# Two modulated layers of attention, Fourier and pooling mixers with final norm

A Trainium2 kernel in raw Bass, and a series of changes to it. Each change is traced through the code, then its result is given.

The sync queue streams weight units into four `raw` slots. After the first `MOD_UNITS` units, the scalar engine copies each unit into `w_hi`, the vector engine writes the remainder into `w_lo`, and the tensor engine adds three products per tile into PSUM banks over `HALVES` = 8 steps of a group. Beside these groups, gpsimd loads modulation chunks into two `modchunk` slots; the vector engine reduces each with eight `job` calls, and `reduced(cg)` adds four columns to `modv`. Attention, the Fourier mixer, pooling, gates and residuals run in the same group loops, with the residual stream in `main`. Each engine runs its own queue, and counting semaphores such as `lo_ready`, `bank_done`, `acc_step` and `root_spread` order the queues.

## The inputs

The reference program's inputs, by name, type and shape:

~~~text
x: float32 [1, 512, 2048]
c: float32 [1, 2048]
ctx: float32 [1, 256, 2048]
c_ctx: float32 [2048]
l0_norm: float32 [2048]
l0_w_mod: float32 [2048, 6144]
l0_b_mod: float32 [6144]
l0_w_in: float32 [2048, 5120]
l0_sink: float32 [12]
l0_w_f: float32 [4, 128, 128]
l0_w_out: float32 [2048, 2048]
l1_norm: float32 [2048]
l1_w_mod: float32 [2048, 6144]
l1_b_mod: float32 [6144]
l1_w_in: float32 [2048, 4096]
l1_w_grp: float32 [4, 512, 512]
l1_scale: float32 [2048]
l1_w_out: float32 [2048, 2048]
final_norm: float32 [2048]
~~~

## The kernel

This version passes the check below. Parts that the changes do not touch are left out, as marked.

~~~python
from contextlib import ExitStack
import numpy as np
import concourse.bass as bass
from concourse import mybir
P = 128
D = 2048
SEQ = 512
CTX = 256
KT = D // P
GROUP = 4
COLS = GROUP * P
HALVES = KT // 2
HEADS, KV_HEADS = 12, 4
GQA = HEADS // KV_HEADS
BLOCKS = SEQ // P
CTX_TILES = CTX // P
STEPS = BLOCKS * GQA
FG = 4
POOL_WINDOWS = (16, 8, 4, 2)
PAD = 8
WIDE = SEQ + 2 * PAD
SCALE = float(P) ** -0.5
EPS = 1e-6
MASKED = -1.0e30
RAW_SLOTS = 4
def starts(*sizes):
    return np.cumsum((0,) + sizes).tolist()
G_K, G_V, G_F, G_Q, G_Z, G_O, G_U, G_GRP, G_Z1, G_O1, G_END = starts(1, 1, 1, 3, 4, 4, 4, 1, 4, 4)
MODS = 8
MOD_UNITS = MODS * HALVES
MOD_ROUNDS = MOD_UNITS // RAW_SLOTS
B_K, B_V, B_F, B_Q, B_Z, B_O, B_U, B_Z1, B_O1 = starts(1, 1, 1, 3, 4, 4, 4, 4)
LOWER, UPPER = (0, 1, 2, 3), (4, 5, 6, 7)
BANKS = ([LOWER, (6, 7, 4, 5), (2, 3, 0, 1), UPPER, LOWER, UPPER] + [LOWER] * 4 + [UPPER, LOWER] * 8)
POOL_BANKS = (UPPER, LOWER, UPPER, LOWER)
M_V, M_F, M_Q, M_Z, M_O, M_U, M_O1, M_END = starts(1, 1, 3, 4, 4, 1, 2)
H_X, H_MIX0, H_L1, H_MIX1 = starts(2 * KT, KT, KT)
T_MIX0, T_MIX1 = 2 * KT, 3 * KT
EARLY = KT - GROUP
SQ_X, SQ_C, SQ_0, SQ_1 = starts(KT, KT, KT)
SUM_0, SUM_1, SUM_END = starts(2 + KT, 2 + KT - GROUP)
PIECES, PIECES_BEFORE = 8, 3
V_C, V_BM0, V_BMB, V_G0, V_G1, V_GF, V_LS, V_SINK, V_ID, V_END = starts(
    2 * KT, 4 * KT, 4 * KT, KT, KT, KT, KT, HEADS, 2)
ALU = mybir.AluOpType
ACT = mybir.ActivationFunctionType
AX = mybir.AxisListType
F32 = mybir.dt.float32
# ... lines 49 to 51 left out
    def __init__(self, eng, sem):
        self.eng, self.sem, self.base, self.n = eng, sem, 0, 0
    def link(self, ins):
        self.n += 1
        ins.then_inc(self.sem, 1)
        self.eng.wait_ge(self.sem, self.base + self.n)
    def loop(self, i, per, first=0):
        self.before, self.per = self.n, per
        self.base = i * per + -per * first
    def end(self, trips):
        assert self.n == self.before + self.per, (self.n - self.before, self.per)
        self.base, self.n = 0, self.before + self.per * trips
def block_tiles(n):
    return max(n - 1, 0), min(n + 2, BLOCKS)
def score_width(k):
    first, end = block_tiles(k // GQA)
    return (end - first) * P + CTX + 1
UNIT_SLOTS = (2, 4, 6, 8, 10, 12, 13)
QUERY_SLOTS = (1, 4, 7)
JOB_SLOTS = (1, 3, 5, 7, 9, 11, 12, 13)
BANK_STEPS = (2,) * STEPS + (4, 4)
BLOCK_SLOTS = (4, 7, 10, 13)
LATE_POOL_TILES = (0, 1, 2, 3)
MIXER_SLOT, FFT_SLOT = 5, 1
BIAS_BANKS = (0, 4)
HALF = SEQ // 2
EVEN_TILES, ODD_TILES = 3, 2
EVEN_COLS, ODD_COLS = HALF + 1, HALF - 1
TURN_COLS = EVEN_TILES * EVEN_COLS + ODD_TILES * ODD_COLS
def build(nc, weights, modb, cond_in, xT, ctxT, vectors, wf, ident_in, identb_in, masks_in, rope_in, dft_tok_in,
          dft_ch_in, edges_in, outT):
    with ExitStack() as whole:
        def sb(name, shape, dt, scope=whole):
            return scope.enter_context(nc.sbuf_tensor(name, shape, dt))
        def sem(name):
            return whole.enter_context(nc.semaphore(name))
# ... lines 88 to 143 left out
        def kv_part(at, shape):
            n = int(np.prod(shape))
            view = kvmem[:, at:at + n]
            return view if len(shape) == 1 else view.rearrange("p (a b) -> p a b", a=shape[0])
        k_keys, k_values, k_kc, k_vc, k_rope, _ = starts(*[n * KV_HEADS for n in (SEQ, SEQ, CTX, CTX)], 2 * SEQ)
        keys = kv_part(k_keys, [KV_HEADS, SEQ])
        values = kv_part(k_values, [BLOCKS, KV_HEADS * P])
        keys_c = kv_part(k_kc, [KV_HEADS, CTX])
        values_c = kv_part(k_vc, [CTX_TILES, KV_HEADS * P])
        probs_cols = 5 * P + 1
        probs = [kv_part(k_rope, [probs_cols]), tmp[:].rearrange("p a n -> p (a n)")[:, 0:probs_cols]]
        ident = kv_part(k_rope + 5 * P + 2, [P])
        identb = kv_part(k_rope + 6 * P + 2, [P // 2]).bitcast(BF16)
        masks = kv_part(k_rope + 6 * P + 2 + P // 2, [P]).bitcast(BF16).rearrange("p (a n) -> p a n", a=2)
        ctx_t = kv_part(k_keys, [KT, CTX])
        rstd_x = kv_part(k_kc, [SEQ])
        rstd_c = kv_part(k_kc + SEQ, [CTX])
        mod_rows = kvmem[:, k_vc:k_vc + COLS]
        cond_cols = kv_part(k_vc + COLS, [KT, 32])
        ssum = ubuf[:, 0, 0:SEQ]
        ps = whole.enter_context(nc.psum_tensor("ps", [P, 8, 512], F32))
        ps_flat = ps[:].rearrange("p b n -> p (b n)")
        MOD_BANK, TOK_BANK, ROOT_BANKS = 4, 4, (5, 6)
        bias_acc = [ubuf[:, 1, 0:SEQ], ubuf[:, 2, 0:SEQ]]
        zbuf = [ubuf[:, 0, 0:SEQ], ubuf[:, 3, 0:SEQ]]
        row_tanh = modchunk[:].rearrange("p a n -> p (a n)")
        last_squares = [tmp[:, 0, 0:SEQ], tmp[:, 1, 0:SEQ], scratch[:], ubuf[:, 1, 0:SEQ]]
        root_rows, eye = ubuf[:, 2, 0:SEQ], ubuf[:, 3, 0:P]
        def turned_tiles(k, dst):
            tiles, j = score_width(k) // P, k % GQA
            return (dst[:, 0:tiles, j * P:(j + 1) * P],
                    ps_flat[:, 6 * 512:6 * 512 + tiles * P].rearrange("p (t q) -> p t q", q=P))
        S_END = 6 * 512 - 256 + 1
        raw_landed = [sem(f"raw_landed{i}") for i in range(RAW_SLOTS)]
        chunk_landed = [sem(f"chunk_landed{i}") for i in range(2)]
        x_landed = sem("x_landed")
        res_landed = sem("res_landed")
        ctx_landed, vec_landed, rope_landed = sem("ctx_landed"), sem("vec_landed"), sem("rope_landed")
        fft_landed, attn_landed, stored = sem("fft_landed"), sem("attn_landed"), sem("stored")
        ones_ready, own = sem("ones_ready"), sem("own")
        cond_tanh, cond_ready = sem("cond_tanh"), sem("cond_ready")
# ... lines 185 to 202 left out
        exp_done, probs_ready, turned = sem("exp_done"), sem("probs_ready"), sem("turned")
        pt_hi_ready, pt_ready, pv_done, y_done = sem("pt_hi_ready"), sem("pt_ready"), sem("pv_done"), sem("y_done")
        tanh_done = sem("tanh_done")
        ubuf_free = sem("ubuf_free")
        p_hi_ready, p_ready, p_used = sem("p_hi_ready"), sem("p_ready"), sem("p_used")
        grp_free = sem("grp_free")
        gain_ready = sem("gain_ready")
        bias_step, bias_reduced, bias_ready = sem("bias_step"), sem("bias_reduced"), sem("bias_ready")
        z_ready = sem("z_ready")
        tok_summed, tok_ready, root_ready = sem("tok_summed"), sem("tok_ready"), sem("root_ready")
        root_spread, root_copied, eye_landed = sem("root_spread"), sem("root_copied"), sem("eye_landed")
        gained, out_ready, pool_out = sem("gained"), sem("out_ready"), sem("pool_out")
        pool_stored = sem("pool_stored")
        block = whole.enter_context(nc.Block())
        @block.sync
        def _(sp):
            def load(src, slot):
                sp.dma_start(raw[:, slot].rearrange("p a n -> p (a n)"), src).then_inc(raw_landed[slot], 16)
            for j in range(RAW_SLOTS):
                load(weights[j], j)
            with sp.Fori(1, MOD_ROUNDS + 1) as q:
                for j in range(RAW_SLOTS):
                    sp.wait_ge(mod_used, q * RAW_SLOTS + (j + 1 - RAW_SLOTS))
                    load(weights[q * RAW_SLOTS + j], j)
            with sp.Fori(1, G_END * HALVES // RAW_SLOTS) as q:
                for j in range(RAW_SLOTS):
                    sp.wait_ge(lo_ready, q * RAW_SLOTS + (j + 1 - RAW_SLOTS))
                    load(weights[q * RAW_SLOTS + (j + MOD_UNITS)], j)
            for t in range(len(LATE_POOL_TILES), KT):
                sp.wait_ge(out_ready, t + 1 - len(LATE_POOL_TILES))
                sp.dma_start(outT[t], main[:, t]).then_inc(stored, 16)
            sp.wait_ge(stored, 16 * (KT - len(LATE_POOL_TILES)))
        @block.gpsimd
        def _(pool):
            def load(src, slot):
                pool.dma_start(modchunk[:, slot], src).then_inc(chunk_landed[slot], 16)
            pool.dma_start(cond_row[:], cond_in).then_inc(cond_row_landed, 16)
            pool.dma_start(ident, ident_in).then_inc(attn_landed, 16)
            pool.dma_start(identb, identb_in).then_inc(attn_landed, 16)
            pool.dma_start(masks, masks_in).then_inc(attn_landed, 16)
            pool.wait_ge(cond_row_ready, 1)
            pool.wait_ge(mod_used, MOD_UNITS)
            for j in range(2):
                load(modb[j], j)
            with pool.Fori(1, M_END * HALVES // 2) as q:
                for j in range(2):
                    pool.wait_ge(acc_step, q * 2 + (j - 1))
                    load(modb[q * 2 + j], j)
            for k, t in enumerate(LATE_POOL_TILES):
                if k == 0:
                    pool.wait_ge(gained, len(LATE_POOL_TILES))
                    pool.wait_ge(root_copied, 1)
                nc.gpsimd.tensor_tensor(main[:, t], main[:, t], rstd[:], ALU.mult).then_inc(pool_out, 1)
                pool.wait_ge(pool_out, k + 1)
                pool.dma_start(outT[t], main[:, t]).then_inc(pool_stored, 16)
            pool.wait_ge(pool_stored, 16 * len(LATE_POOL_TILES))
        @block.scalar
        def _(act):
            def hi(n, j, grp=0, free=True):
                slot = j % RAW_SLOTS
                act.wait_ge(raw_landed[slot], (n * 2 + (j // RAW_SLOTS + 1 + MOD_ROUNDS)) * 16)
                if grp is None:
                    act.wait_ge(p_used, 2 * (j - 2) + 2)
                elif free and j <= HALVES:
                    act.wait_ge(weights_used, (n - grp) * (HALVES - 1) + (j - 1))
                nc.scalar.copy(w_hi[:, j % 2], raw[:, slot]).then_inc(hi_ready, 1)
            def square(index, x, n):
                if index >= 2:
                    act.wait_ge(sq_summed, index - 1)
                nc.scalar.activation(tmp[:, index % 2, 0:n], x, ACT.Square).then_inc(squared, 1)
            def root(k, dst):
                act.wait_ge(var_ready, k)
                nc.scalar.activation(dst, dst, ACT.Sqrt).then_inc(rstd_ready, 1)
            def split(index, x, dst, bias=None):
                act.wait_ge(tile_ready, index + 1 - (KT if index >= H_L1 else 0))
                if bias is None:
                    ins = nc.scalar.copy(dst, x)
                else:
                    ins = nc.scalar.activation(dst, x, ACT.Identity, bias=bias)
                ins.then_inc(split_hi, 1)
            def group(n, b, evac=None, ctx_banks=None, side=None, grp=0):
                for s in range(HALVES - 1):
                    hi(n, s + 2, grp=grp)
                    if side:
                        side(s)
                if evac:
                    for m in range(GROUP):
                        act.wait_ge(bank_done, b * GROUP + m + 1)
                        nc.scalar.copy(evac(m), ps[:, BANKS[b][m]]).then_inc(bank_free, 1)
                else:
                    act.wait_ge(bank_done, (b + 1) * GROUP)
                if ctx_banks:
                    act.wait_ge(cbank_done, ctx_banks)
                hi(n, HALVES + 1)
# ... lines 297 to 308 left out
            act.wait_ge(sinks_ready, 1)
            nc.scalar.copy(sink_hi[:, :, 0], vec[:, V_SINK:V_ID]).then_inc(sinks_hi_ready, 1)
            def mod_square(cg, s):
                if cg not in range(1, 5):
# ... lines 313 to 322 left out
            for cg in range(MODS):
# ... lines 324 to 326 left out
                if cg:
                    act.wait_ge(rows_turned, cg)
                nc.scalar.copy(mod_rows, ps[:, cg % 2]).then_inc(rows_ready, 1)
            root(1, rstd_x)
            root(2, rstd_c)
# ... lines 332 to 346 left out
            def swap_beside(first, src):
                def side(s):
                    if 1 <= s <= GROUP:
                        k = first + s - 1
                        swap(k, src(s - 1), tmp[:, k % 2, 0:SEQ], k - 1 if k >= 2 else None)
                return side
            def piece(dst, src):
                nc.scalar.activation(dst, src, ACT.Identity).then_inc(piece_hi, 1)
            def keys_and_first_queries(i):
                piece(k_hi[:, 0:SEQ], keys[:, i])
                piece(k_hi[:, SEQ:], keys_c[:, i])
                piece(q_hi[:, 0], main[:, bass.ds(i * GQA + FG, GQA), 0:P])
# ... lines 359 to 363 left out
            def copy_mixers(s):
                if s == MIXER_SLOT:
                    for g in range(FG):
                        act.wait_ge(mixer_done, 2 * (g // 2) + 2)
                        nc.scalar.copy(mixer[:, g], ps[:, 4 + g // 2, (g % 2) * 2 * P:(g % 2 + 1) * 2 * P]
                                       ).then_inc(mixer_ready, 1)
            group(G_F, B_F, lambda m: main[:, m], side=copy_mixers)
            def fourier_beside(s):
# ... lines 372 to 378 left out
                if 0 <= f < FG:
# ... lines 380 to 383 left out
                    nc.scalar.copy(main[:, f, 0:HALF + 1:HALF], out[:, 0:HALF + 1:HALF])
                    nc.scalar.copy(tmp[:, f % 2, 0:ODD_COLS], out[:, EVEN_COLS:]).then_inc(odd_ready, 1)
            group(G_Q, B_Q, lambda m: main[:, GROUP + m], side=fourier_beside)
            group(G_Q + 1, B_Q + 1, lambda m: main[:, 2 * GROUP + m],
                  side=swap_beside(GROUP, lambda m: main[:, GROUP + m]))
            def before_attention(s):
                swap_beside(2 * GROUP, lambda m: main[:, 2 * GROUP + m])(s)
                if s == GROUP + 1:
                    act.wait_ge(roped, 2 * GROUP)
                    keys_and_first_queries(0)
            group(G_Q + 2, B_Q + 2, lambda m: main[:, 3 * GROUP + m], side=before_attention)
            def tanh_bank(b, ready, m):
                act.wait_ge(bank_done, b * GROUP + (m + 1))
                act.wait_ge(tile_ready, ready + (m - 1))
                nc.scalar.activation(tmp[:, m % 2, 0:SEQ], ps[:, m], ACT.Tanh, scale=0.5).then_inc(tanh_done, 1)
            def residual_squares(b, added, t0):
                for m in range(GROUP):
                    act.wait_ge(bank_free, b * GROUP + (m + 1))
                    act.wait_ge(sq_added, added + (m + 1))
                    nc.scalar.activation(tmp[:, m % 2, 0:SEQ], main[:, t0 + m], ACT.Square).then_inc(squared, 1)
            def reload_x(q):
                act.wait_ge(split_done, H_MIX0 + 4 * q + 4)
                part = slice(4 * q, 4 * q + 4)
                act.dma_start(main[:, part], xT[part].rearrange("t p n -> p t n")).then_inc(res_landed, 16)
            def attention(i, first=False, last=False):
                piece(v_hi[:, 0:BLOCKS], values[:, :, bass.ds(i * P, P)])
                piece(v_hi[:, BLOCKS:], values_c[:, :, bass.ds(i * P, P)])
                for k in range(STEPS + 2):
# ... lines 412 to 422 left out
                    if 1 <= k <= STEPS:
                        act.wait_ge(turned, i * STEPS + k)
                        nc.scalar.copy(*turned_tiles(k - 1, pt_hi)).then_inc(pt_hi_ready, 1)
                    if k < STEPS:
                        width = score_width(k)
# ... lines 428 to 452 left out
            def scaled_hi(t):
                nc.scalar.activation(h_hi[:, t], main[:, t], ACT.Identity,
                                     scale=gain[:, 2, t:t + 1]).then_inc(split_hi, 1)
# ... lines 456 to 462 left out
                def reload_beside(s):
                    if s == 1:
                        reload_x(3)
# ... lines 466 to 469 left out
            def pooled_hi(g, kt):
                act.wait_ge(ubuf_free, GROUP * (g + 1) + kt + 1)
                if g:
                    act.wait_ge(p_used, GROUP * (g - 1) + kt + 1)
                nc.scalar.copy(p_hi[:, kt], pooled[:, GROUP * g + kt]).then_inc(p_hi_ready, 1)
            def root_beside(s):
                if s == 2:
                    root(3, rstd[:])
            def pooled_beside(s):
                if 2 <= s < 2 + GROUP:
                    pooled_hi(0, s - 2)
# ... lines 481 to 493 left out
            def tanh_gate(g, m):
                act.wait_ge(z_ready, g * GROUP + m + 1)
                act.wait_ge(tile_ready, T_MIX1 + g * GROUP + m - 1)
                nc.scalar.activation(tmp[:, m % 2, 0:SEQ], zbuf[m % 2], ACT.Tanh, scale=0.5,
                                     bias=zbias[:, 1, m:m + 1]).then_inc(tanh_done, 1)
            def gate_beside(g):
                def side(s):
                    if g >= 0 and s < GROUP:
                        tanh_gate(g, s)
                    if g == GROUP - 2 and 2 * s < EARLY:
                        split(H_MIX1 + 2 * s, pooled[:, 2 * s], h_hi[:, 2 * s])
                        split(H_MIX1 + 2 * s + 1, pooled[:, 2 * s + 1], h_hi[:, 2 * s + 1])
                    if g == GROUP - 1 and s < GROUP:
                        split(H_MIX1 + EARLY + s, pooled[:, EARLY + s], h_hi[:, EARLY + s])
# ... lines 508 to 510 left out
            for i in range(GROUP - 1):
                group(G_O1 + i, B_O1 + i, side=gate_beside(GROUP - 1) if i == 0 else None, grp=1)
                residual_squares(B_O1 + i, SUM_1 + i * GROUP, i * GROUP)
                if i == 0:
                    act.dma_start(eye, ident_in).then_inc(eye_landed, 16)
                    act.wait_ge(squared, SQ_1 + GROUP)
                    for t in LATE_POOL_TILES:
                        nc.scalar.activation(main[:, t], main[:, t], ACT.Identity,
                                             scale=vec[:, V_GF + t:V_GF + t + 1]).then_inc(gained, 1)
            for s in range(HALVES - 2):
                hi(G_END - 1, s + 2, grp=1)
            for m in range(GROUP):
                act.wait_ge(bank_free, (B_O1 + 3) * GROUP + m + 1)
                if m == 0:
                    act.wait_ge(sq_added, SUM_END)
                nc.scalar.activation(last_squares[m], main[:, EARLY + m], ACT.Square).then_inc(squared, 1)
            act.wait_ge(tok_ready, 1)
            nc.scalar.activation(root_rows.rearrange("p (a b) -> p a b", a=BLOCKS),
                                 tok_stat[:, 1].unsqueeze(2).broadcast_to([P, BLOCKS, P]), ACT.Sqrt).then_inc(root_ready, 1)
            act.wait_ge(root_spread, 2)
            nc.scalar.copy(rstd[:], ps[:, ROOT_BANKS[1]]).then_inc(root_copied, 1)
        @block.vector
        def _(dve):
            chain = Chain(dve, own)
            modv_flat = modv[:].rearrange("p a t -> p (a t)")
            def lo(n, j):
                dve.wait_ge(hi_ready, n * HALVES + (j + 1))
                nc.vector.tensor_tensor(w_lo[:, j % 2], raw[:, j % RAW_SLOTS], w_hi[:, j % 2].bitcast(F32),
                                        ALU.subtract).then_inc(lo_ready, 1)
            def job(cg, j):
                half = j % 2
                dve.wait_ge(chunk_landed[half], (cg * GROUP + (j // 2 + 1)) * 16)
                nc.vector.tensor_tensor_reduce(
                    out=modchunk[:, half], in0=modchunk[:, half], in1=cond_row[:, half * (D // 2):(half + 1) * (D // 2)],
                    scale=0.5, scalar=0.0, op0=ALU.mult, op1=ALU.add,
                    accum_out=modacc[:, half, j // 2:j // 2 + 1]).then_inc(acc_step, 1)
            def reduced(cg):
                dve.wait_ge(acc_step, cg * HALVES + HALVES)
                chain.link(nc.vector.tensor_tensor(modsum[:], modacc[:, 0], modacc[:, 1], ALU.add))
                nc.vector.tensor_tensor(modv_flat[:, bass.ds(cg * GROUP, GROUP)], modsum[:],
                                        vec[:, bass.ds(cg * GROUP + V_BMB, GROUP)], ALU.add).then_inc(modv_ready, 1)
            def group(n, cg=None, finish=None, side=None, last=False):
                for s in range(HALVES - 1 if not last else HALVES - 2):
                    lo(n, s + 2)
                    if cg is not None:
                        job(cg, s)
                    if side:
                        side(s)
                if cg is not None:
                    job(cg, HALVES - 1)
                    reduced(cg)
                if finish:
                    finish()
                if not last:
                    lo(n, HALVES + 1)
            def variance(k, sums, dst, n):
                if k > 2:
                    dve.wait_ge(ssum_done, k - 2)
                if k > 1:
                    dve.wait_ge(var_ready, k - 1)
                chain.link(nc.vector.tensor_scalar(scratch[:, 0:n], sums, 1.0 / D, EPS, ALU.mult, ALU.add))
                nc.vector.reciprocal(dst, scratch[:, 0:n]).then_inc(var_ready, 1)
            def normed(x, dst, g, r):
                nc.vector.scalar_tensor_tensor(out=dst, in0=x, scalar=g, in1=r, op0=ALU.mult,
                                               op1=ALU.mult).then_inc(tile_ready, 1)
            def split(index, x, hi_part, dst, shift=None):
                dve.wait_ge(split_hi, index + 1)
                h = hi_part.bitcast(F32)
                if shift is None:
                    ins = nc.vector.tensor_tensor(dst, x, h, ALU.subtract)
                else:
# ... lines 582 to 592 left out
            def rotate_beside(first, x):
                def side(s):
                    if 1 <= s <= GROUP:
                        k = first + s - 1
                        for part in range(3):
                            rotate_part(k, x(s - 1), tmp[:, k % 2, 0:SEQ], part)
                return side
            def residual(b, t0, layer_gate):
                for m in range(GROUP):
                    dve.wait_ge(bank_done, b * GROUP + (m + 1))
                    t = t0 + m
                    nc.vector.scalar_tensor_tensor(out=main[:, t], in0=ps[:, BANKS[b][m]],
                                                   scalar=modv[:, layer_gate, t:t + 1], in1=main[:, t], op0=ALU.mult,
                                                   op1=ALU.add).then_inc(bank_free, 1)
            def clear_sum():
                for half in range(2):
                    nc.vector.memset(ssum[:, half * CTX:(half + 1) * CTX], 0.0).then_inc(sq_added, 1)
            def add_squares(index, added):
                for m in range(GROUP):
                    dve.wait_ge(squared, index + (m + 1))
                    dve.wait_ge(sq_added, added + (m + 2))
                    nc.vector.tensor_tensor(ssum, ssum, tmp[:, m % 2, 0:SEQ], ALU.add).then_inc(sq_added, 1)
# ... lines 615 to 653 left out
            def normed_pair(t):
                normed(main[:, t], main[:, t], gain[:, 0, t:t + 1], rstd_x)
                normed(ctx_t[:, t], ctx_t[:, t], gain[:, 1, t:t + 1], rstd_c)
# ... lines 657 to 662 left out
            def finish_keys():
                for m in range(GROUP):
                    dve.wait_ge(cbank_done, 2 * (m // 2) + 2)
                    nc.vector.tensor_copy(keys_c[:, m], ps[:, 4 + m // 2, (m % 2) * CTX:(m % 2 + 1) * CTX]
                                          ).then_inc(cbank_free, 1)
            def finish_values():
                for m in range(CTX_TILES):
                    dve.wait_ge(cbank_done, GROUP + m + 1)
                    nc.vector.tensor_copy(values_c[:, m], ps[:, m]).then_inc(cbank_free, 1)
# ... lines 672 to 697 left out
            def piece(count, dst, src, hi_part):
                dve.wait_ge(piece_hi, count)
                nc.vector.tensor_tensor(dst, src, hi_part.bitcast(F32), ALU.subtract).then_inc(piece_ready, 1)
            def keys_and_first_queries(i):
                piece(i * PIECES + 1, k_lo[:, 0:SEQ], keys[:, i], k_hi[:, 0:SEQ])
                piece(i * PIECES + 2, k_lo[:, SEQ:], keys_c[:, i], k_hi[:, SEQ:])
                piece(i * PIECES + 3, q_lo[:, 0], main[:, bass.ds(i * GQA + FG, GQA), 0:P], q_hi[:, 0])
            def before_attention(s):
                rotate_beside(2 * GROUP, lambda m: main[:, 2 * GROUP + m])(s)
                if s == GROUP + 1:
                    keys_and_first_queries(0)
            group(G_Q + 2, M_Q + 2, side=before_attention)
            def attention(i, first=False, last=False):
                for k in range(STEPS + 2):
                    par = k % 2
                    if k in BLOCK_SLOTS:
                        n = BLOCK_SLOTS.index(k)
                        dve.wait_ge(pv_done, i * BLOCKS + (n + 1))
                        nc.vector.tensor_scalar(main[:, bass.ds(i * GQA + FG, GQA), n * P:(n + 1) * P],
                                                ps[:, 7, P:512].rearrange("p (j q) -> p j q", j=GQA),
# ... lines 718 to 757 left out
                reduced(i + M_Z)
                dve.wait_ge(y_done, i * BLOCKS + BLOCKS)
                if last:
                    lo(i + G_Z, HALVES + 1)
# ... lines 762 to 768 left out
            chain.end(KV_HEADS - 2)
            attention(KV_HEADS - 1, last=True)
            for t in range(EARLY, KT):
                split(H_MIX0 + t, main[:, t], h_hi[:, t], h_lo[:, t])
            def scaled_lo(t):
                dve.wait_ge(split_hi, H_L1 + t + 1)
                nc.vector.scalar_tensor_tensor(out=h_lo[:, t], in0=main[:, t], scalar=gain[:, 2, t:t + 1],
                                               in1=h_hi[:, t].bitcast(F32), op0=ALU.mult,
                                               op1=ALU.subtract).then_inc(split_done, 1)
            def clear_beside(s):
                if s == HALVES - 2:
                    clear_sum()
                    dve.wait_ge(res_landed, 16 * 4)
            def scale_beside(s):
                if 2 * s < EARLY:
                    scaled_lo(2 * s)
                    scaled_lo(2 * s + 1)
            for i in range(GROUP):
                if i == 0:
                    dve.wait_ge(modv_ready, GROUP)
                if i == GROUP - 1:
                    dve.wait_ge(modv_ready, M_O + 3)
                    nc.vector.scalar_tensor_tensor(out=gain[:, 2], in0=modv[:, 2], scalar=1.0, in1=vec[:, V_G1:V_GF],
                                                   op0=ALU.add, op1=ALU.mult).then_inc(gain_ready, 1)
                    nc.vector.tensor_scalar(vec[:, V_LS:V_SINK], vec[:, V_LS:V_SINK], 0.5, None, ALU.mult)
                group(G_O + i, M_O + i, lambda: residual(B_O + i, i * GROUP, 0),
                      side=(clear_beside, None, None, scale_beside)[i])
                add_squares(SQ_0 + i * GROUP, SUM_0 + i * GROUP)
            for m in range(GROUP):
                scaled_lo(EARLY + m)
            def open_pool():
                variance(3, ps[:, 0], rstd[:], SEQ)
                for m in range(GROUP):
                    pads = ubuf[:, m].rearrange("p (a b) -> p a b", b=PAD)[:, 0:WIDE // PAD:WIDE // PAD - 1]
                    nc.vector.memset(pads, 0.0).then_inc(ubuf_free, 1)
            def normed_banks(g):
                for m in range(GROUP):
                    dve.wait_ge(bank_done, (B_U + g) * GROUP + m + 1)
                    nc.vector.tensor_tensor(ubuf[:, m, PAD:PAD + SEQ], ps[:, BANKS[B_U + g][m]], rstd[:],
                                            ALU.mult).then_inc(bank_free, 1)
            def pool_tile(g, m):
# ... lines 810 to 825 left out
            def pooled_lo(g, kt):
                dve.wait_ge(p_hi_ready, GROUP * g + kt + 1)
                nc.vector.tensor_tensor(p_lo[:, kt], pooled[:, GROUP * g + kt], p_hi[:, kt].bitcast(F32),
                                        ALU.subtract).then_inc(p_ready, 1)
            def root_beside(s):
                if s == 1:
                    open_pool()
                if s == HALVES - 2:
                    dve.wait_ge(rstd_ready, 3)
            def pool_beside(g):
                def side(s):
                    if s < GROUP:
                        pool_tile(g, s)
                    if g == 2 and 2 <= s < 2 + GROUP:
                        pooled_lo(0, s - 2)
                return side
            group(G_U, M_U, lambda: normed_banks(0), side=root_beside)
            for i in range(1, GROUP):
                group(G_U + i, None, lambda: normed_banks(i), side=pool_beside(i - 1))
            def bias_job(g, j):
                for r in range(2):
                    kt = 2 * j + r
                    if r == 0:
                        dve.wait_ge(raw_landed[j % RAW_SLOTS],
                                    ((G_Z1 + g) * 2 + j // RAW_SLOTS + 1 + MOD_ROUNDS) * 16)
                    shift = modv[:, 1, kt:kt + 1]
                    if kt:
                        dve.wait_ge(bias_step, g * KT + kt)
                        ins = nc.vector.scalar_tensor_tensor(out=bias_acc[g % 2], in0=raw[:, j % RAW_SLOTS, r],
                                                             scalar=shift, in1=bias_acc[g % 2],
                                                             op0=ALU.mult, op1=ALU.add)
                    else:
                        ins = nc.vector.tensor_scalar(bias_acc[g % 2], raw[:, j % RAW_SLOTS, r], shift, None, ALU.mult)
                    ins.then_inc(bias_step, 1)
# ... lines 860 to 869 left out
            def scaled_z(g, m):
                b = B_Z1 + g
                dve.wait_ge(bank_done, b * GROUP + m + 1)
                nc.vector.tensor_tensor(zbuf[m % 2], ps[:, BANKS[b][m]], rstd[:], ALU.mult).then_inc(bank_free, 1)
                dve.wait_ge(bank_free, b * GROUP + m + 1)
                dve.sem_inc(z_ready, 1)
# ... lines 876 to 884 left out
                def side(s):
                    if 0 <= g and s < GROUP:
                        gate_pooled(g, s)
                        if s + 2 < GROUP:
                            scaled_z(g, s + 2)
                    if g == GROUP - 2 and 2 * s < EARLY:
                        split(H_MIX1 + 2 * s, pooled[:, 2 * s], h_hi[:, 2 * s], h_lo[:, 2 * s])
                        split(H_MIX1 + 2 * s + 1, pooled[:, 2 * s + 1], h_hi[:, 2 * s + 1], h_lo[:, 2 * s + 1])
                    if g == GROUP - 1 and s < GROUP:
                        split(H_MIX1 + EARLY + s, pooled[:, EARLY + s], h_hi[:, EARLY + s], h_lo[:, EARLY + s])
                    if g < GROUP - 1:
                        if s + 3 <= HALVES - 1:
                            bias_job(g + 1, s + 3)
                        elif g + 2 < GROUP:
                            bias_job(g + 2, s + 3 - HALVES)
# ... lines 900 to 907 left out
            for g in range(GROUP):
                bias_job(g, 2)
                group(G_Z1 + g, None, lambda: finish_z(g), side=gate_beside(g - 1))
            def open_sums(s):
                gate_beside(GROUP - 1)(s)
                if s == GROUP:
                    clear_sum()
            for i in range(GROUP - 1):
                group(G_O1 + i, M_O1 + i if i < 2 else None, lambda: residual(B_O1 + i, i * GROUP, 3),
                      side=open_sums if i == 0 else None)
                add_squares(SQ_1 + i * GROUP, SUM_1 + i * GROUP)
            dve.wait_ge(modv_ready, M_END)
            group(G_END - 1, None, lambda: residual(B_O1 + 3, 3 * GROUP, 3), last=True)
            dve.wait_ge(tok_summed, 1)
            chain.link(nc.vector.tensor_scalar(tok_stat[:, 0], ps[:, TOK_BANK, 0:BLOCKS], 1.0 / D, EPS, ALU.mult, ALU.add))
            nc.vector.reciprocal(tok_stat[:, 1], tok_stat[:, 0]).then_inc(tok_ready, 1)
            dve.wait_ge(root_spread, 1)
            for t in range(len(LATE_POOL_TILES), KT):
                nc.vector.scalar_tensor_tensor(out=main[:, t], in0=main[:, t], scalar=vec[:, V_GF + t:V_GF + t + 1],
                                               in1=ps[:, ROOT_BANKS[0]], op0=ALU.mult, op1=ALU.mult).then_inc(out_ready, 1)
        @block.tensor
        def _(pe):
            def mm(out, lhsT, rhs, start, stop):
                return nc.tensor.matmul(out, lhsT, rhs, start=start, stop=stop, skip_group_check=True)
            def three(out, a_hi, a_lo, b_hi, b_lo, start, stop):
                mm(out, a_hi, b_hi, start, False)
                mm(out, a_hi, b_lo, False, False)
                return mm(out, a_lo, b_hi, False, stop)
            def unit_bank(s, m, bank):
                for r in range(2):
                    kt, cols = 2 * s + r, slice(m * P, (m + 1) * P)
                    ins = three(ps[:, bank], w_hi[:, s % 2, r, cols], w_lo[:, s % 2, r, cols],
                                h_hi[:, kt], h_lo[:, kt], kt == 0, kt == KT - 1)
                return ins
            def context_bank(s, m):
                for r in range(2):
                    kt, cols = 2 * s + r, slice(m * P, (m + 1) * P)
                    ins = three(ps[:, 4 + m // 2, (m % 2) * CTX:(m % 2 + 1) * CTX], w_hi[:, s % 2, r, cols],
                                w_lo[:, s % 2, r, cols], hc_hi[:, kt], hc_lo[:, kt], kt == 0 and m % 2 == 0, kt == KT - 1)
                return ins
            def token_bank(s, m, bank, x_hi=h_hi, x_lo=h_lo):
                for r in range(2):
                    kt, toks = 2 * s + r, slice(m * P, (m + 1) * P)
                    ins = three(ps[:, bank], x_hi[:, kt, toks], x_lo[:, kt, toks],
                                w_hi[:, s % 2, r], w_lo[:, s % 2, r], kt == 0, kt == KT - 1)
                return ins
            def unit(n, s, m, bank):
                if m == 0:
                    pe.wait_ge(lo_ready, n * HALVES + (s + 1))
# ... lines 957 to 961 left out
            def group(n, b, split_base=None, beside=None):
                for s in range(HALVES):
                    if split_base is not None:
                        pe.wait_ge(split_done, split_base + 2 * s + 2)
                    if s == 0:
                        pe.wait_ge(bank_free, (b - 1) * GROUP)
                    for m in range(GROUP):
                        unit(n, s, m, BANKS[b][m])
                    if beside:
                        beside(s)
            def mod_square(cg, s):
# ... lines 973 to 976 left out
                pe.wait_ge(squared, index + 1)
                mm(ps[:, bank, 0:n], ones, tmp[:, index % 2, 0:n], t == 0, t == KT - 1).then_inc(sq_summed, 1)
            def turn_rows(cg):
                pe.wait_ge(rows_ready, cg + 1)
# ... lines 981 to 1076 left out
            def scores(i, k):
                n, j = divmod(k, GQA)
                first, end = block_tiles(n)
                if j == 0:
                    pe.wait_ge(piece_ready, i * PIECES + (PIECES_BEFORE if n == 0 else 5 + n))
                if k:
                    pe.wait_ge(exp_done, i * STEPS + k)
# ... lines 1084 to 1092 left out
                mm(ps[:, 5, CTX:CTX + 2], ones_r[:], sink_hi[:, head], False, False)
                mm(ps[:, 5, CTX:CTX + 2], ones_r[:], sink_lo[:, head], False, True).then_inc(scores_done, 1)
            def turn(i, k):
                pe.wait_ge(probs_ready, i * STEPS + (k + 1))
                if k and k % GQA == 0:
                    pe.wait_ge(y_done, i * BLOCKS + k // GQA)
                for t in range(score_width(k) // P):
                    ins = nc.tensor.transpose(ps_flat[:, 6 * 512 + t * P:6 * 512 + (t + 1) * P],
                                              probs[k % 2][:, t * P:(t + 1) * P], ident)
                ins.then_inc(turned, 1)
            def attend(i, n):
# ... lines 1104 to 1111 left out
                ins.then_inc(pv_done, 1)
            def attention(i, first=False):
                step = 0
                def filler(count):
# ... lines 1116 to 1125 left out
                for k, count in enumerate(BANK_STEPS):
# ... lines 1127 to 1134 left out
                    if not (first and k == 0):
                        filler(count)
                pe.wait_ge(y_done, i * BLOCKS + BLOCKS)
            attention(0, first=True)
            with pe.Fori(1, KV_HEADS) as i:
# ... lines 1140 to 1142 left out
            def sum_squares(s):
                if s == 1:
                    pe.wait_ge(bank_free, (B_O + GROUP) * GROUP)
                    pe.wait_ge(sq_added, SUM_1)
                    mm(ps[:, 0], ones, ssum, True, True).then_inc(ssum_done, 1)
            group(G_U, B_U, H_L1, beside=sum_squares)
            pe.wait_ge(var_ready, 3)
# ... lines 1150 to 1185 left out
            for i in range(GROUP - 1):
                group(G_O1 + i, B_O1 + i, H_MIX1 if i == 0 else None)
            def token_sums(squares, start=False, stop=False):
                for b in range(BLOCKS):
                    ins = mm(ps[:, TOK_BANK, b:b + 1], squares[:, b * P:(b + 1) * P], ones[:, 0:1], start and b == 0, stop)
                return ins
            def sum_early(s):
                if s == HALVES - 2:
                    pe.wait_ge(bank_free, (B_O1 + 3) * GROUP)
                    pe.wait_ge(sq_added, SUM_END)
                    token_sums(ssum, start=True)
            for s in range(HALVES):
                if s == 0:
                    pe.wait_ge(bank_free, (B_O1 + 2) * GROUP)
                for m in range(GROUP):
                    unit(G_END - 1, s, m, BANKS[B_O1 + 3][m])
                    if s == HALVES - 1 and m == 2:
                        pe.wait_ge(squared, SQ_1 + EARLY + 1)
                        token_sums(last_squares[0])
                sum_early(s)
            for m in range(1, GROUP):
                pe.wait_ge(squared, SQ_1 + EARLY + m + 1)
                ins = token_sums(last_squares[m], stop=m == GROUP - 1)
            ins.then_inc(tok_summed, 1)
            pe.wait_ge(root_ready, 1)
            pe.wait_ge(eye_landed, 16)
            for bank in ROOT_BANKS:
                for b in range(BLOCKS):
                    ins = mm(ps[:, bank, b * P:(b + 1) * P], root_rows[:, b * P:(b + 1) * P], eye, b == 0, True)
                ins.then_inc(root_spread, 1)
def stream(w, col_groups):
    parts = [w[:, g * COLS:(g + 1) * COLS].reshape(-1, 2, P, COLS).transpose(0, 2, 1, 3).reshape(-1, P, 2 * COLS)
             for g in col_groups]
    return np.concatenate(parts)
def rows(w):
    return w.reshape(2, D // 2, -1, P).transpose(2, 0, 3, 1).reshape(-1, P, D // 2)
def per_partition(v):
    return v.reshape(-1, P).T
def rope_tables():
    pairs = P // 4
    inv = 1.0 / 10000.0 ** (np.arange(pairs) / pairs)
    tok = np.arange(SEQ)
# ... lines 1228 to 1256 left out
def layouts(x, c, ctx, c_ctx, l0_norm, l0_w_mod, l0_b_mod, l0_w_in, l0_sink, l0_w_f, l0_w_out,
# ... lines 1258 to 1271 left out
    unit_rows = np.tile(np.eye(32, 2, dtype=np.float32), (4, 1))
# ... lines 1273 to 1284 left out
def kernel(**inputs):
# ... lines 1286 to 1290 left out
    for name, a in {**layouts(**{k: np.asarray(v) for k, v in inputs.items()}), **constants()}.items():
        arrays[f"in_{name}"] = np.ascontiguousarray(a)
        args.append(nc.dram_tensor(f"in_{name}", a.shape, mybir.dt.from_np(a.dtype), kind="ExternalInput").ap())
    out = nc.dram_tensor("out", (KT, P, SEQ), F32, kind="ExternalOutput").ap()
# ... lines 1295 to 1298 left out
~~~

## The check

Each version is built for the chip and then run in the instruction-level simulator with its race detector on. The run must end, and the outputs must be finite and agree with the reference within bounds. A version can fail by a data race (a PSUM bank conflict among them), a semaphore race, a deadlock, NaN or inf, wrong values, a read of memory that it has not written, or a refusal by the build. The simulator fills memory that was never written with NaN and refuses most reads of bytes that still belong to an earlier tile.

## Change 1, to the kernel above

This one passes the check and is taken as given; some later changes start from it.

~~~diff
--- before.py
+++ after.py
@@ -549,10 +549,10 @@
                 chain.link(nc.vector.tensor_tensor(modsum[:], modacc[:, 0], modacc[:, 1], ALU.add))
                 nc.vector.tensor_tensor(modv_flat[:, bass.ds(cg * GROUP, GROUP)], modsum[:],
                                         vec[:, bass.ds(cg * GROUP + V_BMB, GROUP)], ALU.add).then_inc(modv_ready, 1)
-            def group(n, cg=None, finish=None, side=None, last=False):
+            def group(n, cg=None, finish=None, side=None, late=False, last=False):
                 for s in range(HALVES - 1 if not last else HALVES - 2):
                     lo(n, s + 2)
-                    if cg is not None:
+                    if cg is not None and not late:
                         job(cg, s)
                     if side:
                         side(s)
~~~

## Change 2, on top of change 1

~~~diff
--- before.py
+++ after.py
@@ -33,7 +33,7 @@
 LOWER, UPPER = (0, 1, 2, 3), (4, 5, 6, 7)
 BANKS = ([LOWER, (6, 7, 4, 5), (2, 3, 0, 1), UPPER, LOWER, UPPER] + [LOWER] * 4 + [UPPER, LOWER] * 8)
 POOL_BANKS = (UPPER, LOWER, UPPER, LOWER)
-M_V, M_F, M_Q, M_Z, M_O, M_U, M_O1, M_END = starts(1, 1, 3, 4, 4, 1, 2)
+M_V, M_F, M_Q, M_Z, M_O, M_U, M_O1, M_END = starts(1, 1, 3, 4, 3, 2, 2)
 H_X, H_MIX0, H_L1, H_MIX1 = starts(2 * KT, KT, KT)
 T_MIX0, T_MIX1 = 2 * KT, 3 * KT
 EARLY = KT - GROUP
@@ -163,7 +163,7 @@
         ssum = ubuf[:, 0, 0:SEQ]
         ps = whole.enter_context(nc.psum_tensor("ps", [P, 8, 512], F32))
         ps_flat = ps[:].rearrange("p b n -> p (b n)")
-        MOD_BANK, TOK_BANK, ROOT_BANKS = 4, 4, (5, 6)
+        MOD_BANK, TOK_BANK, ROOT_BANK = 4, 4, 5
         bias_acc = [ubuf[:, 1, 0:SEQ], ubuf[:, 2, 0:SEQ]]
         zbuf = [ubuf[:, 0, 0:SEQ], ubuf[:, 3, 0:SEQ]]
         row_tanh = modchunk[:].rearrange("p a n -> p (a n)")
@@ -212,7 +212,6 @@
         tok_summed, tok_ready, root_ready = sem("tok_summed"), sem("tok_ready"), sem("root_ready")
         root_spread, root_copied, eye_landed = sem("root_spread"), sem("root_copied"), sem("eye_landed")
         gained, out_ready, pool_out = sem("gained"), sem("out_ready"), sem("pool_out")
-        pool_stored = sem("pool_stored")
         block = whole.enter_context(nc.Block())
         @block.sync
         def _(sp):
@@ -231,7 +230,7 @@
             for t in range(len(LATE_POOL_TILES), KT):
                 sp.wait_ge(out_ready, t + 1 - len(LATE_POOL_TILES))
                 sp.dma_start(outT[t], main[:, t]).then_inc(stored, 16)
-            sp.wait_ge(stored, 16 * (KT - len(LATE_POOL_TILES)))
+            sp.wait_ge(stored, 16 * KT)
         @block.gpsimd
         def _(pool):
             def load(src, slot):
@@ -254,8 +253,7 @@
                     pool.wait_ge(root_copied, 1)
                 nc.gpsimd.tensor_tensor(main[:, t], main[:, t], rstd[:], ALU.mult).then_inc(pool_out, 1)
                 pool.wait_ge(pool_out, k + 1)
-                pool.dma_start(outT[t], main[:, t]).then_inc(pool_stored, 16)
-            pool.wait_ge(pool_stored, 16 * len(LATE_POOL_TILES))
+                pool.dma_start(outT[t], main[:, t]).then_inc(stored, 16)
         @block.scalar
         def _(act):
             def hi(n, j, grp=0, free=True):
@@ -527,8 +525,8 @@
             act.wait_ge(tok_ready, 1)
             nc.scalar.activation(root_rows.rearrange("p (a b) -> p a b", a=BLOCKS),
                                  tok_stat[:, 1].unsqueeze(2).broadcast_to([P, BLOCKS, P]), ACT.Sqrt).then_inc(root_ready, 1)
-            act.wait_ge(root_spread, 2)
-            nc.scalar.copy(rstd[:], ps[:, ROOT_BANKS[1]]).then_inc(root_copied, 1)
+            act.wait_ge(root_spread, 1)
+            nc.scalar.copy(rstd[:], ps[:, ROOT_BANK]).then_inc(root_copied, 1)
         @block.vector
         def _(dve):
             chain = Chain(dve, own)
@@ -556,8 +554,12 @@
                         job(cg, s)
                     if side:
                         side(s)
+                    if cg is not None and late and s >= GROUP:
+                        for j in range(2 * (s - GROUP), 2 * (s - GROUP) + 2):
+                            job(cg, j)
                 if cg is not None:
-                    job(cg, HALVES - 1)
+                    for j in range(HALVES - 2 if late else HALVES - 1, HALVES):
+                        job(cg, j)
                     reduced(cg)
                 if finish:
                     finish()
@@ -787,11 +789,11 @@
                 if i == 0:
                     dve.wait_ge(modv_ready, GROUP)
                 if i == GROUP - 1:
-                    dve.wait_ge(modv_ready, M_O + 3)
+                    dve.wait_ge(modv_ready, M_U)
                     nc.vector.scalar_tensor_tensor(out=gain[:, 2], in0=modv[:, 2], scalar=1.0, in1=vec[:, V_G1:V_GF],
                                                    op0=ALU.add, op1=ALU.mult).then_inc(gain_ready, 1)
                     nc.vector.tensor_scalar(vec[:, V_LS:V_SINK], vec[:, V_LS:V_SINK], 0.5, None, ALU.mult)
-                group(G_O + i, M_O + i, lambda: residual(B_O + i, i * GROUP, 0),
+                group(G_O + i, M_O + i if i < GROUP - 1 else None, lambda: residual(B_O + i, i * GROUP, 0),
                       side=(clear_beside, None, None, scale_beside)[i])
                 add_squares(SQ_0 + i * GROUP, SUM_0 + i * GROUP)
             for m in range(GROUP):
@@ -839,9 +841,10 @@
                     if g == 2 and 2 <= s < 2 + GROUP:
                         pooled_lo(0, s - 2)
                 return side
-            group(G_U, M_U, lambda: normed_banks(0), side=root_beside)
-            for i in range(1, GROUP):
-                group(G_U + i, None, lambda: normed_banks(i), side=pool_beside(i - 1))
+            group(G_U, None, lambda: normed_banks(0), side=root_beside)
+            group(G_U + 1, M_U, lambda: normed_banks(1), side=pool_beside(0), late=True)
+            group(G_U + 2, M_U + 1, lambda: normed_banks(2), side=pool_beside(1), late=True)
+            group(G_U + 3, None, lambda: normed_banks(3), side=pool_beside(2))
             def bias_job(g, j):
                 for r in range(2):
                     kt = 2 * j + r
@@ -924,7 +927,7 @@
             dve.wait_ge(root_spread, 1)
             for t in range(len(LATE_POOL_TILES), KT):
                 nc.vector.scalar_tensor_tensor(out=main[:, t], in0=main[:, t], scalar=vec[:, V_GF + t:V_GF + t + 1],
-                                               in1=ps[:, ROOT_BANKS[0]], op0=ALU.mult, op1=ALU.mult).then_inc(out_ready, 1)
+                                               in1=ps[:, ROOT_BANK], op0=ALU.mult, op1=ALU.mult).then_inc(out_ready, 1)
         @block.tensor
         def _(pe):
             def mm(out, lhsT, rhs, start, stop):
@@ -1209,10 +1212,9 @@
             ins.then_inc(tok_summed, 1)
             pe.wait_ge(root_ready, 1)
             pe.wait_ge(eye_landed, 16)
-            for bank in ROOT_BANKS:
-                for b in range(BLOCKS):
-                    ins = mm(ps[:, bank, b * P:(b + 1) * P], root_rows[:, b * P:(b + 1) * P], eye, b == 0, True)
-                ins.then_inc(root_spread, 1)
+            for b in range(BLOCKS):
+                ins = mm(ps[:, ROOT_BANK, b * P:(b + 1) * P], root_rows[:, b * P:(b + 1) * P], eye, b == 0, True)
+            ins.then_inc(root_spread, 1)
 def stream(w, col_groups):
     parts = [w[:, g * COLS:(g + 1) * COLS].reshape(-1, 2, P, COLS).transpose(0, 2, 1, 3).reshape(-1, P, 2 * COLS)
              for g in col_groups]
~~~

The change moves one modulation chunk from the `G_O` groups to late jobs in the `G_U` groups, spreads the root into one PSUM bank, and counts all output stores on `stored`. Two things are to be checked: whether the scalar copy and the vector products may both read `ROOT_BANK` after the same `root_spread` count, and whether `stored` reaches `16 * KT` only when every store has landed.

The tensor engine writes four matmuls into `ps[:, ROOT_BANK]`, bank 5, and the last increments `root_spread` to 1. The scalar queue passes `act.wait_ge(root_spread, 1)` and copies that bank into `rstd[:]`. The vector queue passes `dve.wait_ge(root_spread, 1)` and issues twelve products, tiles 4 to 15, each with `in1=ps[:, ROOT_BANK]`. Every such read covers 512 fp32 on 128 partitions, so the whole 2048-byte bank in all four quadrants.

The scalar queue's earlier `act.wait_ge(tok_ready, 1)` reaches back only to the `reciprocal`, which stands before the products. One count therefore starts both engines on bank 5, unordered. The Trainium skill's page "PSUM — Partial Sum Buffer" counts read against read as a collision: nothing arbitrates, and colliding readers mostly get wrong data.

By count alone, `stored` would take 16 from each of 12 stores on sync and 4 on gpsimd, 256 in all, and `16 * KT` is 256. The full sum would need every store. The shared bank is a data race.

Verdict: it fails with a data race.

Result: the version failed with a data race.

~~~text
PsumBankConflict: PSUM bank conflict (core 0): Activation READ(ps) and the earlier DVE READ(ps) both use PSUM bank 5, partitions 0-31, and nothing orders them: the earlier instruction is DVE instruction #1338 and engine Activation is only synchronized with DVE instructions through #1326. Two engines may not access one 2048-byte PSUM bank within the same 32-partition quadrant at the same time, reads included and whether or not their bytes overlap (here partitions 0-127 on DVE and 0-127 on Activation): the bank is one single-ported RAM per partition and the hardware does not arbitrate. On trn2 the NEFF runs to completion and NRT reports TRAINIUM_NC_ERROR_TYPE_PSUM_COLLISION (NRT_EXEC_COMPLETED_WITH_ERR, code 1004), a colliding read can return corrupted data and a colliding Activation or DVE write is mostly dropped; measured for every pairing of a PE write, an Activation read or write and a DVE read or write in one block, clean across quadrants and across banks. Order the two with a semaphore wait, or put them on different banks. (neuron-cc's scheduler fences such pairs, in a pass concourse does not run; Tile serializes the accesses to each PSUM bank.)
[cut]
~~~

## Change 3, on top of change 1

This one passes the check and is taken as given; some later changes start from it.

~~~diff
--- before.py
+++ after.py
@@ -556,8 +556,12 @@
                         job(cg, s)
                     if side:
                         side(s)
+                    if cg is not None and late and s >= GROUP:
+                        for j in range(2 * (s - GROUP), 2 * (s - GROUP) + 2):
+                            job(cg, j)
                 if cg is not None:
-                    job(cg, HALVES - 1)
+                    for j in range(HALVES - 2 if late else HALVES - 1, HALVES):
+                        job(cg, j)
                     reduced(cg)
                 if finish:
                     finish()
~~~

## Change 4, to the kernel above

~~~diff
--- before.py
+++ after.py
@@ -33,7 +33,7 @@
 LOWER, UPPER = (0, 1, 2, 3), (4, 5, 6, 7)
 BANKS = ([LOWER, (6, 7, 4, 5), (2, 3, 0, 1), UPPER, LOWER, UPPER] + [LOWER] * 4 + [UPPER, LOWER] * 8)
 POOL_BANKS = (UPPER, LOWER, UPPER, LOWER)
-M_V, M_F, M_Q, M_Z, M_O, M_U, M_O1, M_END = starts(1, 1, 3, 4, 4, 1, 2)
+M_V, M_F, M_Q, M_Z, M_O, M_U, M_O1, M_END = starts(1, 1, 3, 4, 3, 2, 2)
 H_X, H_MIX0, H_L1, H_MIX1 = starts(2 * KT, KT, KT)
 T_MIX0, T_MIX1 = 2 * KT, 3 * KT
 EARLY = KT - GROUP
@@ -786,12 +786,14 @@
             for i in range(GROUP):
                 if i == 0:
                     dve.wait_ge(modv_ready, GROUP)
+                    dve.wait_ge(res_landed, 16 * 3)
                 if i == GROUP - 1:
-                    dve.wait_ge(modv_ready, M_O + 3)
+                    dve.wait_ge(modv_ready, M_U)
                     nc.vector.scalar_tensor_tensor(out=gain[:, 2], in0=modv[:, 2], scalar=1.0, in1=vec[:, V_G1:V_GF],
                                                    op0=ALU.add, op1=ALU.mult).then_inc(gain_ready, 1)
                     nc.vector.tensor_scalar(vec[:, V_LS:V_SINK], vec[:, V_LS:V_SINK], 0.5, None, ALU.mult)
-                group(G_O + i, M_O + i, lambda: residual(B_O + i, i * GROUP, 0),
+                    dve.wait_ge(res_landed, 16 * 4)
+                group(G_O + i, M_O + i if i < GROUP - 1 else None, lambda: residual(B_O + i, i * GROUP, 0),
                       side=(clear_beside, None, None, scale_beside)[i])
                 add_squares(SQ_0 + i * GROUP, SUM_0 + i * GROUP)
             for m in range(GROUP):
~~~

The change renumbers `M_U`, gives the last `G_O` group no modulation chunk, and adds waits on `res_landed` in that loop. Two things are to be checked: whether the vector engine's `group` calls take every chunk below `M_END` once and in the order that `chunk_landed` and `acc_step` count, and whether each `res_landed` wait can be met without vector work placed after it.

`starts(1, 1, 3, 4, 3, 2, 2)` gives `M_U` = 12 and `M_O1` = 14. The `G_O` groups take chunks 9, 10, 11 and none, `group(G_U, M_U, ...)` takes 12, and the `G_O1` groups take 14 and 15. Chunk 13 is skipped. After chunk 12 `acc_step` is 104; gpsimd's load 106 needs 105, so each slot stops at 53 loads, while `job(14, 0)` waits for 57 * 16. Those two waits block each other.

An earlier fault comes first, at `i == 0` of the `G_O` loop: `dve.wait_ge(res_landed, 16 * 3)`. Four `reload_x` transfers add 16 each. The fourth waits for `split_done` at 32 + 12 + 4 = 48, and the splits of tiles 12 to 15 stand before this loop, so it can be in flight while the wait is pending.

The Trainium skill's page "DMA: Bandwidth & Descriptors" says completion is not FIFO per issuing engine. So 48 can include the fourth transfer's increments: a semaphore race. `clear_beside` still waits for 64 before `residual` reads, so this count alone would not harm a chip.

Verdict: it fails with a semaphore race.

Result: the version failed with a semaphore race.

~~~text
SemaphoreRace: Activation (I-1208) increments semaphore 107:res_landed from 48 to 64 and is not ordered after DVE (I-3231)'s wait for it >= 48, which can be met by Activation (I-1131) (incremented it to 16), Activation (I-1159) (incremented it to 32), Activation (I-1177) (incremented it to 48) and also by Activation (I-1159) (incremented it to 32), Activation (I-1177) (incremented it to 48) and this update: on hardware the wait may pass after either.
~~~

## Change 5, on top of change 3

~~~diff
--- before.py
+++ after.py
@@ -33,7 +33,7 @@
 LOWER, UPPER = (0, 1, 2, 3), (4, 5, 6, 7)
 BANKS = ([LOWER, (6, 7, 4, 5), (2, 3, 0, 1), UPPER, LOWER, UPPER] + [LOWER] * 4 + [UPPER, LOWER] * 8)
 POOL_BANKS = (UPPER, LOWER, UPPER, LOWER)
-M_V, M_F, M_Q, M_Z, M_O, M_U, M_O1, M_END = starts(1, 1, 3, 4, 4, 1, 2)
+M_V, M_F, M_Q, M_Z, M_O, M_U, M_O1, M_END = starts(1, 1, 3, 4, 3, 2, 2)
 H_X, H_MIX0, H_L1, H_MIX1 = starts(2 * KT, KT, KT)
 T_MIX0, T_MIX1 = 2 * KT, 3 * KT
 EARLY = KT - GROUP
@@ -791,11 +791,11 @@
                 if i == 0:
                     dve.wait_ge(modv_ready, GROUP)
                 if i == GROUP - 1:
-                    dve.wait_ge(modv_ready, M_O + 3)
+                    dve.wait_ge(modv_ready, M_U)
                     nc.vector.scalar_tensor_tensor(out=gain[:, 2], in0=modv[:, 2], scalar=1.0, in1=vec[:, V_G1:V_GF],
                                                    op0=ALU.add, op1=ALU.mult).then_inc(gain_ready, 1)
                     nc.vector.tensor_scalar(vec[:, V_LS:V_SINK], vec[:, V_LS:V_SINK], 0.5, None, ALU.mult)
-                group(G_O + i, M_O + i, lambda: residual(B_O + i, i * GROUP, 0),
+                group(G_O + i, M_O + i if i < GROUP - 1 else None, lambda: residual(B_O + i, i * GROUP, 0),
                       side=(clear_beside, None, None, scale_beside)[i])
                 add_squares(SQ_0 + i * GROUP, SUM_0 + i * GROUP)
             for m in range(GROUP):
@@ -843,9 +843,10 @@
                     if g == 2 and 2 <= s < 2 + GROUP:
                         pooled_lo(0, s - 2)
                 return side
-            group(G_U, M_U, lambda: normed_banks(0), side=root_beside)
-            for i in range(1, GROUP):
-                group(G_U + i, None, lambda: normed_banks(i), side=pool_beside(i - 1))
+            group(G_U, None, lambda: normed_banks(0), side=root_beside)
+            group(G_U + 1, M_U, lambda: normed_banks(1), side=pool_beside(0), late=True)
+            group(G_U + 2, M_U + 1, lambda: normed_banks(2), side=pool_beside(1), late=True)
+            group(G_U + 3, None, lambda: normed_banks(3), side=pool_beside(2))
             def bias_job(g, j):
                 for r in range(2):
                     kt = 2 * j + r
~~~

The change moves a modulation chunk out of the last `G_O` group and runs chunks `M_U` and `M_U + 1` as late jobs in the second and third `G_U` groups. Two things are to be checked: whether `modv_ready` reaching `M_U` means all of `modv[:, 2]` is written before `gain` reads it, and whether the jobs follow the chunk order that `chunk_landed` and `acc_step` count.

`reduced(cg)` writes four columns of `modv_flat` from `cg * GROUP`, and that write itself increments `modv_ready`. A row of `modv` has 16 columns, so `modv[:, 2]` is columns 32 to 47, chunks 8 to 11. `M_O` stays 9 and `M_U` becomes 12. `reduced(i + M_Z)` covers 5 to 8, and `G_O` trips 0 to 2 reduce 9, 10 and 11 ahead of trip 3. The count 12 is thus reached by work already issued, and `gain` reads four finished chunks.

The following calls with a chunk are `G_U + 1` with 12, `G_U + 2` with 13, then `G_O1` with 14 and 15. A late call issues j = 0 to 5 in pairs at s = 4, 5, 6, then 6 and 7, before `reduced(cg)`. Job number L = 8 * cg + j therefore rises by one each time. Load L waits for `acc_step` at L - 1, so job L - 2 has left the same slot. At 96 finished jobs loads 96 and 97 are released, and each later job releases one more. The wait `(cg * GROUP + (j // 2 + 1)) * 16` counts exactly that slot's loads.

Verdict: it passes the check.

Result: the version passed the check.

## Change 6, on top of change 3

~~~diff
--- before.py
+++ after.py
@@ -33,7 +33,7 @@
 LOWER, UPPER = (0, 1, 2, 3), (4, 5, 6, 7)
 BANKS = ([LOWER, (6, 7, 4, 5), (2, 3, 0, 1), UPPER, LOWER, UPPER] + [LOWER] * 4 + [UPPER, LOWER] * 8)
 POOL_BANKS = (UPPER, LOWER, UPPER, LOWER)
-M_V, M_F, M_Q, M_Z, M_O, M_U, M_O1, M_END = starts(1, 1, 3, 4, 4, 1, 2)
+M_V, M_F, M_Q, M_Z, M_O, M_U, M_O1, M_END = starts(1, 1, 3, 4, 3, 2, 2)
 H_X, H_MIX0, H_L1, H_MIX1 = starts(2 * KT, KT, KT)
 T_MIX0, T_MIX1 = 2 * KT, 3 * KT
 EARLY = KT - GROUP
@@ -795,7 +795,7 @@
                     nc.vector.scalar_tensor_tensor(out=gain[:, 2], in0=modv[:, 2], scalar=1.0, in1=vec[:, V_G1:V_GF],
                                                    op0=ALU.add, op1=ALU.mult).then_inc(gain_ready, 1)
                     nc.vector.tensor_scalar(vec[:, V_LS:V_SINK], vec[:, V_LS:V_SINK], 0.5, None, ALU.mult)
-                group(G_O + i, M_O + i, lambda: residual(B_O + i, i * GROUP, 0),
+                group(G_O + i, M_O + i if i < GROUP - 1 else None, lambda: residual(B_O + i, i * GROUP, 0),
                       side=(clear_beside, None, None, scale_beside)[i])
                 add_squares(SQ_0 + i * GROUP, SUM_0 + i * GROUP)
             for m in range(GROUP):
@@ -843,9 +843,10 @@
                     if g == 2 and 2 <= s < 2 + GROUP:
                         pooled_lo(0, s - 2)
                 return side
-            group(G_U, M_U, lambda: normed_banks(0), side=root_beside)
-            for i in range(1, GROUP):
-                group(G_U + i, None, lambda: normed_banks(i), side=pool_beside(i - 1))
+            group(G_U, None, lambda: normed_banks(0), side=root_beside)
+            group(G_U + 1, M_U, lambda: normed_banks(1), side=pool_beside(0), late=True)
+            group(G_U + 2, M_U + 1, lambda: normed_banks(2), side=pool_beside(1), late=True)
+            group(G_U + 3, None, lambda: normed_banks(3), side=pool_beside(2))
             def bias_job(g, j):
                 for r in range(2):
                     kt = 2 * j + r
~~~

The change moves a modulation chunk from the last `G_O` group into late jobs of two `G_U` groups, leaving the wait on `M_O + 3` as written. Two things are to be checked: whether that `modv_ready` count is reachable there and covers all of `modv[:, 2]`, and whether every chunk up to `M_END` is reduced once, in order, before the reads of `modv[:, 3]`.

`M_O` is 1 + 1 + 3 + 4 = 9 in the new numbering, so `dve.wait_ge(modv_ready, M_O + 3)` waits for 12, which is also the new `M_U`. `G_O` trips 0 to 2 reduce chunks 9, 10 and 11 before trip 3 reaches that line, so the twelfth increment lies ahead of it on the same queue. With four columns per chunk, `modv[:, 2]` is chunks 8 to 11, all inside that count.

Trip 3 and `G_U` pass no chunk, `G_U + 1` takes 12, `G_U + 2` takes 13, and `G_O1` takes 14 and 15. Each late call issues jobs 0 to 5 at s = 4, 5, 6 and then 6 and 7, eight before `reduced(cg)`. `residual(B_O1 + i, i * GROUP, 3)` reads chunk 12 + i. Its first two trips run after `reduced(14)` and `reduced(15)`, whose waits for `acc_step` at 120 and 128 count vector jobs queued behind the writes of chunks 12 to 14. The third trip follows both. The last group stands behind `dve.wait_ge(modv_ready, M_END)`, 16. Each read finds its chunk written.

Verdict: it passes the check.

Result: the version passed the check.
